# Two transformer layers with attention, MLP and product-key expert lookup

A Trainium2 kernel in Tile, and a series of changes to it. Each change is traced through the code, then its result is given.

The kernel processes 256 tokens of width 1024 as two blocks of 128 partitions. `weights` loads a unit into `raw` and splits it into a rounded part `wh` and a remainder `wl`, whose slots lie in the pools that `cycle` names; `mm3` forms a product from three matmuls. `in_line` chains matmuls and transposes in the order in which the code issues them, and `defer` with `tick` moves the transposes of finished results behind a later block of matmuls. Layer one runs two causal attentions, gating and an MLP; layer two runs a dilated attention, a spatial gate and a routing step that ranks sub-key scores and scatters gate weights into the table `gd`. All 16384 experts are then evaluated, multiplied by that table and summed into four `acc` tiles.

## The inputs

The reference program's inputs, by name, type and shape:

~~~text
x: float32 [1, 256, 1024]
positions: int32 [1, 256]
g_pre_mix: float32 [1, 1024]
w_in: float32 [1, 1024, 4256]
b_gate: float32 [1, 2048]
g_q_norm: float32 [1, 384]
w_uq: float32 [1, 384, 768]
g_kv_norm: float32 [1, 256]
w_ukv: float32 [1, 256, 1024]
w_branch_a: float32 [1, 512, 1024]
w_branch_b: float32 [1, 512, 1024]
w_out: float32 [1, 1024, 1024]
g_post_mix: float32 [1, 1024]
g_pre_mlp: float32 [1, 1024]
w_up: float32 [1, 1024, 4096]
w_down: float32 [1, 4096, 1024]
g_post_mlp: float32 [1, 1024]
norm1_g_2: float32 [1, 1024]
w_in_2: float32 [1, 1024, 2560]
ln_v_g_2: float32 [1, 512]
ln_v_b_2: float32 [1, 512]
w_spatial_2: float32 [1, 8, 128, 128]
b_spatial_2: float32 [1, 8, 128]
out_norm_a_g_2: float32 [1, 512]
out_norm_b_g_2: float32 [1, 512]
w_out_2: float32 [1, 1024, 1024]
norm2_g_2: float32 [1, 1024]
w_query_2: float32 [1, 1024, 2048]
sub_keys_2: float32 [1, 2, 128, 128]
expert_u_2: float32 [1, 16384, 1024]
expert_v_2: float32 [1, 16384, 1024]
final_norm_g_2: float32 [1024]
~~~

## The kernel

This version passes the check below.

~~~python
from contextlib import ExitStack
import numpy as np
import concourse.bass as bass
import concourse.tile as tile
from concourse import mybir
from concourse._compat import with_exitstack
F32 = mybir.dt.float32
F32R = mybir.dt.float32r
I32 = mybir.dt.int32
U32 = mybir.dt.uint32
AF = mybir.ActivationFunctionType
OP = mybir.AluOpType
AX = mybir.AxisListType
PSUM = bass.MemoryType.PSUM
DRAM = bass.MemoryType.DRAM
P = 128
S = 256
TB = 2
D = 1024
KB = 8
EPS = 1e-6
NEG = -1.0e30
LOW = -3.0e38
NE = 16384
NCHUNK = NE // P
NACT = 52
NSC = 12
QSTEPS = (13, 6)
UCOLS = 2048
C_CAUS = 0
C_DIL = C_CAUS + 256
C_R2 = C_DIL + 512
C_FREQ = C_R2 + 128
C_I50 = C_FREQ + 24
C_TOK = C_I50 + 50
C_N = C_TOK + 2
STAIR = [(0, 0, 1, 16), (16, 1, 1, 8), (24, 2, 1, 5), (29, 3, 1, 4), (33, 4, 1, 3), (36, 5, 3, 2), (42, 8, 8, 1)]
NCAND = 50
W1_BLOCKS = [(1536, 384), (1920, 288), (0, 512), (512, 512), (1024, 512)]
def constants():
    c = np.zeros((P, C_N), np.float32)
    q = np.arange(P)[:, None]
    k = np.arange(P)[None, :]
    c[:, C_CAUS + 128:C_CAUS + 256] = np.where(k <= q, 0.0, NEG)
    for tb in range(TB):
        i = tb * P + np.arange(P)[:, None]
        j = np.arange(S)[None, :]
        n = (np.abs(i - j) <= 64).astype(np.float64) + ((i - j) % 4 == 0) + ((i - j) % 16 == 0)
        c[:, C_DIL + tb * S:C_DIL + (tb + 1) * S] = np.where(n > 0, 8.0 * np.log(np.maximum(n, 1.0)), NEG)
    inv = np.float32(1.0) / (np.float32(10000.0) ** (np.arange(0, 64, 2, dtype=np.float32) / np.float32(64)))
    for tb in range(TB):
        ang = (tb * P + np.arange(P, dtype=np.float32))[:, None] * inv[None, :]
        c[:, C_R2 + tb * 64:C_R2 + tb * 64 + 32] = np.cos(ang)
        c[:, C_R2 + tb * 64 + 32:C_R2 + tb * 64 + 64] = np.sin(ang)
    for o, r in ((0, 16), (8, 32)):
        f = np.float32(500000.0) ** (-np.arange(r // 2, dtype=np.float32) * np.float32(2.0 / r))
        c[:, C_FREQ + o:C_FREQ + o + r // 2] = f
    c[:, C_I50:C_I50 + NCAND] = np.arange(NCAND)
    c[:, C_TOK] = np.arange(P)
    c[:, C_TOK + 1] = P + np.arange(P)
    return c
@with_exitstack
def block_kernel(ctx: ExitStack, tc: tile.TileContext, a, out, dbg=None):
    nc = tc.nc
    vec, act, pe, pool = nc.vector, nc.scalar, nc.tensor, nc.gpsimd
    const = ctx.enter_context(tc.tile_pool(name="const", bufs=1))
    ring = ctx.enter_context(tc.tile_pool(name="ring", bufs=1))
    small = ctx.enter_context(tc.tile_pool(name="small", bufs=4))
    hp = ctx.enter_context(tc.tile_pool(name="hp", bufs=1))
    ps = ctx.enter_context(tc.tile_pool(name="ps", bufs=1, space=PSUM))
    dram = ctx.enter_context(tc.tile_pool(name="dram", bufs=1, space=DRAM))
    xres = dram.tile([P, TB, D], F32, name="xres")
    gd = dram.tile([NE * S, 1], F32, name="gd")
    def dump(name, t):
        if dbg and name in dbg:
            for tb in range(TB):
                act.dma_start(out=dbg[name][:, tb, :], in_=t[tb])
    cycle, last_raw, last_split = [ring], [None], [None]
    count = [0, 0]
    helpers = [[vec, vec, pool]]
    def weights(name, u, pieces=(1024, 1024), engines=()):
        raw = ring.tile([P, UCOLS], F32, name="raw", bufs=3)
        last_raw[0] = nc.sync.dma_start(out=raw[:, :sum(pieces)], in_=a[name][u])
        count[0] += 1
        pl = cycle[count[0] % len(cycle)]
        got, c0 = [], 0
        for n in pieces:
            h = pl.tile([P, 1024], F32R, name="wh", bufs=2 * cycle.count(pl) if len(cycle) > 1 else 4)
            l = pl.tile([P, 1024], F32R, name="wl", bufs=2 * cycle.count(pl) if len(cycle) > 1 else 4)
            act.activation(h[:, :n], raw[:, c0:c0 + n], AF.Copy)
            count[1] += 1
            turns_ = engines or helpers[0]
            eng = turns_[count[1] % len(turns_)]
            last_split[0] = eng.tensor_tensor(l[:, :n], raw[:, c0:c0 + n], h[:, :n].bitcast(F32), op=OP.subtract)
            got.append((h, l))
            c0 += n
        return got
    def after(first, second):
        tc.add_manual_dep(second.ins, first.ins.name, mybir.DependencyInfo(
            mybir.DependencyClass.NoSync, mybir.DependencyReason.DATA), reason="issue order")
    line = [True, None]
    late = []
    def matmul(p, x, y, start, stop):
        in_line(pe.matmul(p, x, y, start=start, stop=stop))
    def in_line(i):
        if line[0]:
            if line[1] is not None:
                after(line[1], i)
            line[1] = i
    def turn(out, src):
        in_line(pe.transpose(out, src, ident))
    def defer(n, f):
        late.append([n, f])
    def tick(n=1):
        for e in late:
            e[0] -= n
        due = [e for e in late if e[0] <= 0]
        late[:] = [e for e in late if e[0] > 0]
        for e in reversed(due):
            e[1]()
    def settle():
        while late:
            tick(100)
    def mm3(p, xh, xl, yh, yl, first, last):
        matmul(p, xh, yh, first, False)
        matmul(p, xh, yl, False, False)
        matmul(p, xl, yh, False, last)
    def split(p, h, l):
        act.activation(h, p, AF.Copy)
        vec.tensor_tensor(l, p, h.bitcast(F32), op=OP.subtract)
    def acc(shape):
        return ps.tile(shape, F32, name="acc", bufs=4)
    def mid(shape):
        return ps.tile(shape, F32, name="mid", bufs=2)
    def tps(shape):
        return ps.tile(shape, F32, name="tps", bufs=2)
    def rsqrt(s0, s1=0.0):
        x, x2, y, t, z = (small.tile([P, 1], F32, name=f"rs_{n}") for n in ("x", "x2", "y", "t", "z"))
        c = 0.375 * 0.375
        vec.tensor_scalar(x, s0, EPS, s1, op0=OP.add, op1=OP.add)
        vec.tensor_scalar(y.bitcast(I32), x.bitcast(I32), -0.5, float(0x5F3759DF), op0=OP.mult, op1=OP.add)
        vec.tensor_scalar(t, y, x, y, op0=OP.mult, op1=OP.mult)
        vec.tensor_scalar(t, t, -10.0 / 3.0, t, op0=OP.add, op1=OP.mult)
        vec.tensor_scalar(y, t, 5.0, y, op0=OP.add, op1=OP.mult)
        vec.tensor_scalar(x2, x, c, None, op0=OP.mult)
        vec.tensor_scalar(t, y, x2, y, op0=OP.mult, op1=OP.mult)
        vec.tensor_scalar(z, y, c, None, op0=OP.mult)
        vec.tensor_scalar(t, t, -10.0 / 3.0, t, op0=OP.add, op1=OP.mult)
        vec.tensor_scalar(z, t, 5.0, z, op0=OP.add, op1=OP.mult)
        return z
    def rstd(srcs, junk, n):
        s = small.tile([P, 2], F32, name="ssq")
        for i, src in enumerate(srcs):
            act.activation(junk[:, i * 512:i * 512 + src.shape[1]], src, AF.Square, scale=float(n) ** -0.5,
                           accum_out=s[:, i:i + 1])
        return rsqrt(s[:, 0:1], s[:, 1:2] if len(srcs) > 1 else 0.0)
    def parts(pl=hp):
        return (pl.tile([P, TB, KB, P], F32R, name="hh"), pl.tile([P, TB, KB, P], F32R, name="hl"))
    def gain_row(pl, name, n, tag="gain"):
        g = pl.tile([P, n], F32, name=tag, bufs=2 if tag == "gain" else 1)
        ap = a[name]
        act.dma_start(out=g[:, :n], in_=bass.AP(tensor=ap.tensor, offset=ap.offset, ap=[[0, P], [1, n]]))
        return g[:, :n]
    def transpose_split(src, nk, dsth, dstl):
        for k0 in range(0, nk, 4):
            n = min(4, nk - k0)
            p = tps([P, 4, P])
            for k in range(n):
                turn(p[:, k, :], src[:, (k0 + k) * P:(k0 + k + 1) * P])
            split(p[:, :n, :], dsth[:, k0:k0 + n, :], dstl[:, k0:k0 + n, :])
    def norm_parts(wk, src, n, gain, dsth, dstl, wait):
        y = xp.tile([P, D], F32, name="ny", bufs=2)
        r = rstd([src[:, c:min(c + 512, n)] for c in range(0, n, 512)], y, n)
        for c in range(0, n, 512):
            e = min(c + 512, n)
            vec.scalar_tensor_tensor(y[:, c:e], src[:, c:e], r, gain[:, c:e], op0=OP.mult, op1=OP.mult)
        defer(wait, lambda: transpose_split(y[:, :n], n // P, dsth, dstl))
    def residual(wk, x, pp, gain):
        y = xp.tile([P, D], F32, name="ny", bufs=2)
        r = rstd(pp, y, D)
        for b in range(2):
            c = slice(b * 512, (b + 1) * 512)
            vec.scalar_tensor_tensor(y[:, c], pp[b], r, gain[:, c], op0=OP.mult, op1=OP.mult)
            vec.tensor_tensor(x[:, c], x[:, c], y[:, c], op=OP.add)
    def project(xh, xl, nk, blocks):
        for _ in projecting(xh, xl, nk, blocks):
            pass
    def projecting(xh, xl, nk, blocks, step=1):
        got = []
        for name, u0, units, w, emit, *engines in blocks:
            ws = []
            for n, pieces in enumerate(units):
                for (h, l), c in zip(weights(name, u0 + n, pieces, engines), pieces):
                    ws += [(h[:, j:j + w], l[:, j:j + w]) for j in range(0, c, w)]
            got.append((ws, w, emit))
        for tb in range(TB):
            for ws, w, emit in got:
                p = acc([P, 512])
                for k in range(nk):
                    mm3(p[:, :w], xh[:, tb, k, :], xl[:, tb, k, :], *ws[k], k == 0, k == nk - 1)
                    if k == nk - 1:
                        tick()
                        emit(tb, p[:, :w])
                    if k % step == step - 1:
                        yield
    def rows_product(xh, xl, name, done):
        ws = [w for u in range(4) for w in weights(name, u)]
        for tb in range(TB):
            pp = [acc([P, 512]) for b in range(2)]
            for k in range(KB):
                for b in range(2):
                    c = slice(b * 512, (b + 1) * 512)
                    mm3(pp[b], xh[:, tb, k, :], xl[:, tb, k, :], ws[k][0][:, c], ws[k][1][:, c], k == 0, k == KB - 1)
            tick()
            done(tb, pp)
    def station(*args):
        for _ in stations(*args):
            pass
    def stations(name, u, xh, xl, tile_, done):
        w = weights(name, u)
        p = tile_([P, 2, S])
        for n in range(2):
            for k in range(KB):
                h, l = (y[:, k * P:(k + 1) * P] for y in w[n])
                mm3(p[:, n, :], h, l, xh[:, :, k, :], xl[:, :, k, :], k == 0, k == KB - 1)
                if n == 1 and k == KB - 1:
                    tick()
                    done(u, p)
                if k % 4 == 3:
                    yield
    def rope(dst, src, cos, sin, nh, half, wk):
        c = cos.unsqueeze(1).to_broadcast([P, nh, half])
        s = sin.unsqueeze(1).to_broadcast([P, nh, half])
        x1, x2 = src[:, :, :half], src[:, :, half:]
        for d, y1, y2, op in ((dst[:, :, :half], x1, x2, OP.subtract), (dst[:, :, half:], x2, x1, OP.add)):
            t = wk.tile([P, 2, 8, 32], F32, name="rope_t", bufs=2)
            ta, tb_ = t[:, 0, :nh, :half], t[:, 1, :nh, :half]
            vec.tensor_tensor(ta, y1, c, op=OP.mult)
            vec.tensor_tensor(tb_, y2, s, op=OP.mult)
            vec.tensor_tensor(d, ta, tb_, op=op)
    def attention(wk, heads, masks, causal, filler):
        keys = [P if causal and tb == 0 else S for tb in range(TB)]
        cols = [slice(tb * keys[0], tb * keys[0] + keys[tb]) for tb in range(TB)]
        blocks = [(0, 0), (0, 1), (1, 1)] if causal else [(0, 0), (0, 1), (1, 0), (1, 1)]
        sm, po = {}, {}
        def scores_(i):
            q, k, v, scale, done = heads[i]
            p = mid([P, 512])
            s = sm[i] = wk.tile([P, 512], F32, name="at_s", bufs=3)
            m = small.tile([P, TB], F32, name="at_m")
            r = small.tile([P, TB], F32, name="at_r")
            for tb in range(TB):
                matmul(p[:, cols[tb]], q[:, tb, :], k[:, :keys[tb] // P, :], True, True)
            for tb in range(TB):
                vec.tensor_tensor_reduce(s[:, cols[tb]], p[:, cols[tb]], masks[tb], 1.0, LOW, op0=OP.add, op1=OP.max,
                                         accum_out=m[:, tb:tb + 1])
            vec.tensor_scalar(m, m, -scale, None, op0=OP.mult)
            for tb in range(TB):
                act.activation(s[:, cols[tb]], s[:, cols[tb]], AF.Exp, bias=m[:, tb:tb + 1], scale=scale,
                               accum_out=r[:, tb:tb + 1])
            vec.reciprocal(r, r)
            for tb in range(TB):
                vec.tensor_scalar(s[:, cols[tb]], s[:, cols[tb]], r[:, tb:tb + 1], None, op0=OP.mult)
        def turned(i):
            s = sm[i]
            t = tps([P, 4, P])
            for n, (kt, tb) in enumerate(blocks):
                c = cols[tb].start + kt * P
                turn(t[:, n, :], s[:, c:c + P])
            sm[i] = wk.tile([P, 4, P], F32, name="at_t", bufs=2)
            act.activation(sm[i][:, :len(blocks), :], t[:, :len(blocks), :], AF.Copy)
        def values(i):
            q, k, v, scale, done = heads[i]
            if i % 2 == 0:
                po[0] = acc([P, S])
            o, st = po[0][64 * (i % 2):64 * (i % 2) + 64], sm.pop(i)
            matmul(o, v(0), st[:, 0:2, :], True, False)
            if causal:
                matmul(o[:, P:], v(1), st[:, 2, :], False, True)
            else:
                matmul(o, v(1), st[:, 2:4, :], False, True)
            if i % 2:
                done(po[0])
        settle()
        scores_(0)
        scores_(1)
        for i in range(len(heads)):
            next(filler, None)
            turned(i)
            if i + 2 < len(heads):
                scores_(i + 2)
            next(filler, None)
            values(i)
        for _ in filler:
            pass
    def head(qT, kT, v, h, scale, done):
        return (qT(h), kT(h), lambda kt: v[:, kt, h * 64:(h + 1) * 64], scale, lambda p: done(h // 2, p))
    def heads_T(src, nblk, width, dst):
        def f():
            p = tps([P, 4, P])
            for b in range(nblk):
                turn(p[:width, b, :], src[:, b * width:(b + 1) * width])
            act.activation(dst[:width], p[:width, :nblk, :], AF.Copy)
        defer(1, f)
    def pair(t):
        return lambda h: t[64 * (h % 2):64 * (h % 2) + 64, :, h // 2, :]
    def gelu(dst, p, wk):
        c = float(np.sqrt(2.0 / np.pi))
        y = wk.tile([P, 512], F32, name="at_s", bufs=3)
        x = wk.tile([P, 4, P], F32, name="at_t", bufs=2).rearrange("p a b -> p (a b)")
        act.activation(y, p, AF.Square)
        act.activation(x, p, AF.Copy)
        vec.tensor_scalar(y, y, 0.044715, 1.0, op0=OP.mult, op1=OP.add)
        vec.tensor_tensor(y, y, x, op=OP.mult)
        act.activation(y, y, AF.Tanh, scale=c)
        vec.tensor_scalar(y, y, 0.5, 0.5, op0=OP.mult, op1=OP.add)
        vec.tensor_tensor(dst, y, x, op=OP.mult)
    p1 = ExitStack()
    xp = p1.enter_context(tc.tile_pool(name="xp", bufs=1))
    x = [xp.tile([P, D], F32, name=f"x{tb}") for tb in range(TB)]
    nc.sync.dma_start(out=x[0], in_=a["x"][0])
    g_pre = gain_row(xp, "g_pre_mix", D)
    ident = const.tile([P, P], F32, name="ident")
    act.dma_start(out=ident, in_=a["ident"])
    nc.sync.dma_start(out=x[1], in_=a["x"][1])
    b1 = ExitStack()
    wk = b1.enter_context(tc.tile_pool(name="wk1", bufs=1))
    b1b = ExitStack()
    wkb = b1b.enter_context(tc.tile_pool(name="wk1b", bufs=1, side="right"))
    hh, hl = parts()
    for tb in range(TB):
        norm_parts(wk, x[tb], D, g_pre, hh[:, tb], hl[:, tb], 1 + tb)
    tick()
    cst = xp.tile([P, C_I50], F32, name="cst")
    act.dma_start(out=cst, in_=a["consts"][:, :C_I50])
    tok = const.tile([P, C_N - C_I50], F32, name="tok")
    act.dma_start(out=tok, in_=a["consts"][:, C_I50:])
    post = const.tile([P, TB], I32, name="post")
    act.dma_start(out=post, in_=a["positions"])
    bgate = const.tile([P, 16], F32, name="bgate")
    act.dma_start(out=bgate, in_=a["b_gate"])
    gq = gain_row(wk, "g_q_norm", 384, tag="gq")
    gkv = gain_row(wk, "g_kv_norm", 256, tag="gkv")
    cqh = wkb.tile([P, TB, 4, P], F32R, name="oah")
    cql = wkb.tile([P, TB, 4, P], F32R, name="oal")
    ckh = wkb.tile([P, TB, 4, P], F32R, name="obh")
    ckl = wkb.tile([P, TB, 4, P], F32R, name="obl")
    krr = [wk.tile([P, 1, 32], F32, name=f"krr{tb}") for tb in range(TB)]
    qaT = wk.tile([P, TB, 4, P], F32, name="qaT")
    kaT = wk.tile([P, TB, 4, P], F32, name="kaT")
    va = wk.tile([P, TB, 512], F32, name="va")
    qbT = wk.tile([P, TB, 8, P], F32, name="qbT")
    kbT = wk.tile([P, TB, 8, P], F32, name="kbT")
    vb = wk.tile([P, TB, 512], F32, name="vb")
    def cnat(p):
        c = wk.tile([P, 512], F32, name="cnat", bufs=2)
        if p is not None:
            act.activation(c[:, :p.shape[1]], p, AF.Copy)
        return c
    def emit_cq(tb, p):
        c = cnat(p)
        norm_parts(wk, c[:, :384], 384, gq, cqh[:, tb], cql[:, tb], 2)
    def emit_ckv(tb, p):
        c = cnat(p)
        rope(krr[tb], c[:, 256:288].rearrange("p (h d) -> p h d", h=1), rcos[:, tb, 8:24], rsin[:, tb, 8:24], 1, 16, wk)
        norm_parts(wk, c[:, :256], 256, gkv, ckh[:, tb], ckl[:, tb], 2)
    def emit_rot(dst):
        def emit(tb, p):
            c = cnat(p)
            rope(c.rearrange("p (h d) -> p h d", h=8)[:, :, :16], p.rearrange("p (h d) -> p h d", h=8)[:, :, :16],
                 rcos[:, tb, 0:8], rsin[:, tb, 0:8], 8, 8, wk)
            heads_T(c, 4, P, dst[:, tb])
        return emit
    def emit_va(tb, p):
        act.activation(va[:, tb, :], p, AF.Copy)
    def emit_uq(b):
        def emit(tb, p):
            c = cnat(p)
            rope(c[:, :384].rearrange("p (h d) -> p h d", h=4)[:, :, 64:],
                 p.rearrange("p (h d) -> p h d", h=4)[:, :, 64:], rcos[:, tb, 8:24], rsin[:, tb, 8:24], 4, 16, wk)
            heads_T(c[:, :384], 4, 96, qbT[:, tb, 4 * b:4 * b + 4, :])
        return emit
    def emit_ukv(b):
        def emit(tb, p):
            pv = p.rearrange("p (h d) -> p h d", h=4)
            c = cnat(None)
            cv = c[:, :384].rearrange("p (h d) -> p h d", h=4)
            act.activation(cv[:, :, :64], pv[:, :, :64], AF.Copy)
            vec.tensor_copy(cv[:, :, 64:], krr[tb].to_broadcast([P, 4, 32]))
            vec.tensor_copy(vb[:, tb, b * 256:(b + 1) * 256].rearrange("p (h d) -> p h d", h=4), pv[:, :, 64:])
            heads_T(c[:, :384], 4, 96, kbT[:, tb, 4 * b:4 * b + 4, :])
        return emit
    whole = [(1024, 1024)] * 2
    project(hh, hl, KB, [(f"w_in_n{W1_BLOCKS[0][0]}", 0, [(768, 768)] * 2, 384, emit_cq)])
    posf = const.tile([P, TB], F32, name="posf")
    vec.tensor_copy(posf, post)
    rsin = const.tile([P, TB, 24], F32, name="rsin")
    rcos = const.tile([P, TB, 24], F32, name="rcos")
    ang = const.tile([P, TB, 24], F32, name="ang")
    trn = const.tile([P, TB, 24], F32, name="trn")
    hpi = const.tile([P, 1], F32, name="hpi")
    vec.memset(hpi, float(np.pi / 2))
    for tb in range(TB):
        vec.tensor_scalar(ang[:, tb, :], cst[:, C_FREQ:C_FREQ + 24], posf[:, tb:tb + 1], None, op0=OP.mult)
    vec.tensor_scalar(trn, ang, float(1.0 / (2.0 * np.pi)), 12582912.0, op0=OP.mult, op1=OP.add)
    vec.tensor_scalar(trn, trn, -12582912.0, None, op0=OP.add)
    rest = 2.0 * np.pi
    for bits in (8, 9, 9, 24):
        e = 2.0 ** (np.floor(np.log2(abs(rest))) - bits + 1)
        c = float(np.float32(np.round(rest / e) * e))
        rest -= c
        vec.scalar_tensor_tensor(ang, trn, -c, ang, op0=OP.mult, op1=OP.add)
    vec.tensor_scalar(ang, ang, 3.1415925, -3.1415925, op0=OP.min, op1=OP.max)
    act.activation(rsin, ang, AF.Sin)
    act.activation(ang, ang, AF.Abs)
    act.activation(rcos, ang, AF.Sin, scale=-1.0, bias=hpi)
    vec.tensor_scalar(bgate, bgate, 0.5, None, op0=OP.mult)
    project(hh, hl, KB, [(f"w_in_n{W1_BLOCKS[1][0]}", 0, [(576, 576)] * 2, 288, emit_ckv)])
    for b, emit in ((2, emit_rot(qaT)), (3, emit_rot(kaT)), (4, emit_va)):
        project(hh, hl, KB, [(f"w_in_n{W1_BLOCKS[b][0]}", 0, whole, 512, emit)])
    for b in range(2):
        project(ckh, ckl, 2, [("w_ukv", b, [(1024,)], 512, emit_ukv(b))])
        project(cqh, cql, 3, [("w_uq", b, [(768, 384)], 384, emit_uq(b))])
    oah = wkb.tile([P, TB, 4, P], F32R, name="oah")
    oal = wkb.tile([P, TB, 4, P], F32R, name="oal")
    obh = wkb.tile([P, TB, 4, P], F32R, name="obh")
    obl = wkb.tile([P, TB, 4, P], F32R, name="obl")
    caus = [cst[:, C_CAUS + 128:C_CAUS + 256], cst[:, C_CAUS:C_CAUS + 256]]
    gates = wkb.tile([P, 16, S], F32, name="gates")
    def out_parts(oh, ol):
        def done(n, p):
            split(p.rearrange("p (b t) -> p b t", b=TB), oh[:, :, n, :], ol[:, :, n, :])
        return done
    def gate_done(u, p):
        for n in range(2):
            act.activation(gates[:, 2 * u + n, :], p[:, n, :], AF.Tanh, scale=0.5, bias=bgate[:, 2 * u + n:2 * u + n + 1])
    def gating():
        for u in range(8):
            yield from stations("w_gate", u, hh, hl, acc, gate_done)
    def whole_head(t):
        return lambda h: t[:96, :, h, :]
    attention(wk, [head(pair(qaT), pair(kaT), va, h, 0.125, out_parts(oah, oal)) for h in range(8)]
              + [head(whole_head(qbT), whole_head(kbT), vb, h, 96.0 ** -0.5, out_parts(obh, obl)) for h in range(8)],
              caus, True, gating())
    b1.close()
    b1 = ExitStack()
    wkx = b1.enter_context(tc.tile_pool(name="wkx", bufs=1, reuse_waits="tile"))
    cycle[:] = [ring, wkx] * 2
    mh, ml = parts()
    for u in range(4):
        ws = weights("w_branch", u)
        for n in range(2):
            n8 = 2 * u + n
            pp = [mid([P, S]), mid([P, S])]
            for p, oh, ol, base in ((pp[0], oah, oal, 0), (pp[1], obh, obl, 4)):
                for k in range(4):
                    h, l = (w[:, (base + k) * P:(base + k + 1) * P] for w in ws[n])
                    mm3(p, h, l, oh[:, :, k, :], ol[:, :, k, :], k == 0, k == 3)
            ma = wkb.tile([P, S], F32, name="ma", bufs=2)
            mb = wkb.tile([P, S], F32, name="mb", bufs=2)
            vec.scalar_tensor_tensor(ma, gates[:, n8, :], 1.0, pp[0], op0=OP.add, op1=OP.mult)
            vec.scalar_tensor_tensor(mb, gates[:, 8 + n8, :], 1.0, pp[1], op0=OP.add, op1=OP.mult)
            vec.tensor_tensor(ma, ma, mb, op=OP.add)
            mv = ma.rearrange("p (b t) -> p b t", b=TB)
            act.activation(mh[:, :, n8, :], mv, AF.Copy, scale=0.5)
            vec.scalar_tensor_tensor(ml[:, :, n8, :], mv, 0.5, mh[:, :, n8, :].bitcast(F32), op0=OP.mult, op1=OP.subtract)
    b1b.close()
    b1b = ExitStack()
    wk = b1b.enter_context(tc.tile_pool(name="wkm", bufs=1, side="right", reuse_waits="tile"))
    hh, hl = parts(wk)
    gpm = gain_row(wk, "g_post_mix", D)
    gpr = gain_row(wk, "g_pre_mlp", D)
    def mixed(tb, pp):
        residual(wk, x[tb], pp, gpm)
        norm_parts(wk, x[tb], D, gpr, hh[:, tb], hl[:, tb], 1 + tb)
    rows_product(mh, ml, "w_out", mixed)
    cycle[:] = [ring, wkx, ring, wkx, wk]
    dump("x1", x)
    gpo = gain_row(xp, "g_post_mlp", D)
    g_n1 = gain_row(xp, "norm1_g", D)
    NZ = 32
    gz = gd.rearrange("(n p f) o -> n p (f o)", p=P, n=NZ)
    zero = wk.tile([P, NE * S // (P * NZ)], F32, name="zero")
    vec.memset(zero, 0.0)
    def zeros(n0, n1):
        for n in range(n0, n1):
            after(last_raw[0], nc.sync.dma_start(out=gz[n], in_=zero))
    mf = {}
    def up_done(u, p):
        r = wk.tile([P, 2, S], F32, name="mr", bufs=2)
        act.activation(r, p, AF.Relu)
        vec.tensor_tensor(r, r, r, op=OP.mult)
        mf[u] = (wk.tile([P, 2, S], F32R, name="mfh", bufs=5), wk.tile([P, 2, S], F32R, name="mfl", bufs=5))
        split(r, *mf[u])
    def down(us, pp, done=None):
        ws = {u: weights("w_down", u) for u in us}
        for tt in ([[0], [1]] if len(us) > 1 else [[0, 1]]):
            for u in us:
                for n in range(2):
                    for tb in tt:
                        t = slice(tb * P, (tb + 1) * P)
                        for b in range(2):
                            c = slice(b * 512, (b + 1) * 512)
                            mm3(pp[tb][b], mf[u][0][:, n, t], mf[u][1][:, n, t], ws[u][n][0][:, c], ws[u][n][1][:, c],
                                u + n == 0, u == 15 and n == 1)
            tick()
            if done:
                done(tt[0], pp[tt[0]])
    hn, hnl = parts()
    def mlp_done(tb, pp):
        residual(wk, x[tb], pp, gpo)
        norm_parts(wk, x[tb], D, g_n1, hn[:, tb], hnl[:, tb], 1 + tb)
    def up_first(b):
        mf[2 * b], mf[2 * b + 1] = ([wk.tile([P, 2, S], F32R, name=n, bufs=5) for n in ("mfh", "mfl")] for _ in range(2))
        def emit(tb, p):
            t = slice(tb * P, (tb + 1) * P)
            r = wk.tile([P, 2, S], F32, name="mr", bufs=2).rearrange("p a b -> p (a b)")
            act.activation(r, p, AF.Relu)
            vec.tensor_tensor(r, r, r, op=OP.mult)
            def f():
                q = tps([P, 4, P])
                for k in range(4):
                    turn(q[:, k, :], r[:, k * P:(k + 1) * P])
                for n in range(2):
                    split(q[:, 2 * n:2 * n + 2, :], mf[2 * b + n][0][:, :, t], mf[2 * b + n][1][:, :, t])
            defer(1, f)
        return emit
    project(hh, hl, KB, [("w_up_n", 2 * b, whole, 512, up_first(b)) + (pool,) * b for b in range(2)])
    pp = None
    LAST = 4
    for u in range(16):
        if u >= 3 and u + 1 < 16:
            station("w_up", u - 3, hh, hl, mid, lambda v, p: up_done(v + 4, p))
        zeros(2 * u, 2 * u + 2)
        if pp is None:
            pp = [[acc([P, 512]) for b in range(2)] for tb in range(TB)]
        if u < 16 - LAST:
            down([u], pp)
    down(range(16 - LAST, 16), pp, mlp_done)
    dump("x2", x)
    cycle[:] = [ring, wkx] * 2
    b1b.close()
    hh, hl = hn, hnl
    b2 = ExitStack()
    wk = b2.enter_context(tc.tile_pool(name="wk2", bufs=1, side="right", reuse_waits="tile"))
    qT = wk.tile([P, TB, 4, P], F32, name="qT")
    kT = wk.tile([P, TB, 4, P], F32, name="kT")
    vd = wk.tile([P, TB, 512], F32, name="vd")
    ua = wk.tile([P, TB, 512], F32, name="ua")
    vn = wk.tile([P, TB, 512], F32, name="vn")
    wsp = wk.tile([P, 8, P], F32, name="wsp")
    act.dma_start(out=wsp, in_=a["w_spatial"])
    bsp = const.tile([P, 8], F32, name="bsp")
    act.dma_start(out=bsp, in_=a["b_spatial"])
    skey = const.tile([P, 2, P], F32, name="skey")
    act.dma_start(out=skey, in_=a["sub_keys"])
    lng = gain_row(wk, "ln_v_g", 512, tag="lng")
    lnb = gain_row(wk, "ln_v_b", 512, tag="lnb")
    ong = gain_row(wk, "out_norm_g", 512, tag="ong")
    ong_t = wk.tile([P, 4], F32, name="ong_t")
    act.dma_start(out=ong_t, in_=a["out_norm_gt"])
    ones2 = wk.tile([P, 2], F32, name="ones2")
    vec.memset(ones2, 1.0)
    gn2 = gain_row(xp, "norm2_g", D)
    def emit_rot2(dst):
        def emit(tb, p):
            c = wk.tile([P, 512], F32, name="cnat", bufs=2)
            o = C_R2 + tb * 64
            rope(c.rearrange("p (h d) -> p h d", h=8), p.rearrange("p (h d) -> p h d", h=8), cst[:, o:o + 32],
                 cst[:, o + 32:o + 64], 8, 32, wk)
            heads_T(c, 4, P, dst[:, tb])
        return emit
    def emit_vd(tb, p):
        act.activation(vd[:, tb, :], p, AF.Copy)
    def emit_ua(tb, p):
        gelu(ua[:, tb, :], p, wk)
    def emit_v(tb, p):
        c = wk.tile([P, 512], F32, name="cnat", bufs=2)
        gelu(c, p, wk)
        st = small.tile([P, 6], F32, name="bn6")
        mv = small.tile([P, 2], F32, name="bn2")
        vec.bn_stats(st, c)
        vec.bn_aggr(mv, st)
        r = rsqrt(mv[:, 1:2])
        vec.tensor_scalar(c, c, mv[:, 0:1], r, op0=OP.subtract, op1=OP.mult)
        vec.tensor_tensor(c, c, lng, op=OP.mult)
        vec.tensor_tensor(vn[:, tb, :], c, lnb, op=OP.add)
    mxh, mxl = parts(wk)
    xnh, xnl = parts()
    project(hh, hl, KB, [("w_in_2", 4, whole, 512, emit_rot2(qT)), ("w_in_2", 6, whole, 512, emit_rot2(kT), pool)])
    project(hh, hl, KB, [("w_in_2", 8, whole, 512, emit_vd)])
    ssq = wk.tile([P, 2, TB], F32, name="mix_ssq")
    sq = wk.tile([P, 4, S], F32, name="mix_sq")
    def dilated(n, p):
        act.activation(sq[:, n, :], p, AF.Square)
        pv = p.rearrange("p (b t) -> p b t", b=TB)
        h, l = mxh[:, :, 4 + n, :], mxl[:, :, 4 + n, :]
        act.activation(h, pv, AF.Copy, scale=ong_t[:, n:n + 1])
        vec.scalar_tensor_tensor(l, pv, ong_t[:, n:n + 1], h.bitcast(F32), op0=OP.mult, op1=OP.subtract)
    def gated():
        for u, emit in ((2, emit_v), (0, emit_ua)):
            yield from projecting(hh, hl, KB, [("w_in_2", u, whole, 512, emit)], 2)
    attention(wk, [head(pair(qT), pair(kT), vd, h, 0.125, dilated) for h in range(8)],
              [cst[:, C_DIL + tb * S:C_DIL + (tb + 1) * S] for tb in range(TB)], False, gated())
    ws = [w for u in range(4) for w in weights("w_out_2", u)]
    ys = []
    for tb in range(TB):
        p = acc([P, 8, 64])
        for gi in range(8):
            matmul(p[:, gi, :], wsp[:, gi, :], vn[:, tb, gi * 64:(gi + 1) * 64], True, True)
        o = wk.tile([P, 512], F32, name="onat", bufs=2)
        vec.tensor_tensor(o.rearrange("p (g c) -> p g c", g=8), p, bsp.unsqueeze(2).to_broadcast([P, 8, 64]), op=OP.add)
        vec.tensor_tensor(o, o, ua[:, tb, :], op=OP.mult)
        y = xp.tile([P, D], F32, name="ny", bufs=2)
        act.activation(y[:, 512:], o, AF.Square, scale=512.0 ** -0.5, accum_out=ssq[:, 0, tb:tb + 1])
        vec.tensor_tensor(y[:, :512], o, ong, op=OP.mult)
        ys.append(y)
    p = tps([P, TB, 2])
    for tb in range(TB):
        for n in range(4):
            matmul(p[:, tb, :], sq[:, n, tb * P:(tb + 1) * P], ones2, n == 0, n == 3)
    vec.tensor_scalar(ssq[:, 1, :], p[:, :, 0], 1.0 / 512.0, None, op0=OP.mult)
    rb = [rsqrt(ssq[:, 1, tb:tb + 1]) for tb in range(TB)]
    ra = [rsqrt(ssq[:, 0, tb:tb + 1]) for tb in range(TB)]
    def mixed_half(tb, first, r):
        for b in range(2):
            c = slice(b * 512, (b + 1) * 512)
            p = acc([P, 512])
            for k in range(first, first + 4):
                mm3(p, mxh[:, tb, k, :], mxl[:, tb, k, :], ws[k][0][:, c], ws[k][1][:, c], k == first, k == first + 3)
            vec.scalar_tensor_tensor(x[tb][:, c], p, r[tb], x[tb][:, c], op0=OP.mult, op1=OP.add)
    for tb in range(TB):
        mixed_half(tb, 4, rb)
        transpose_split(ys[tb][:, :512], 4, mxh[:, tb, 0:4, :], mxl[:, tb, 0:4, :])
    for tb in range(TB):
        mixed_half(tb, 0, ra)
        tick()
        act.dma_start(out=xres[:, tb, :], in_=x[tb])
        norm_parts(wk, x[tb], D, gn2, xnh[:, tb], xnl[:, tb], 1 + tb)
    dump("x3", x)
    b2.close()
    pqs = ExitStack()
    pq = pqs.enter_context(tc.tile_pool(name="pq", bufs=1, side="right", reuse_waits="tile"))
    scattered = []
    HG = 2
    turns = [None]
    def turn_of(i):
        if turns[0] is not None:
            after(turns[0], i)
    def best16(vals, idx, src, n, first=False):
        w = pq.tile([P, P], F32, name="tk_w", bufs=2)
        i = vec.max(vals[:, 0:8], src)
        if first:
            turn_of(i)
        vec.max_index(idx[:, 0:8], vals[:, 0:8], src)
        vec.match_replace(w[:, :n], vals[:, 0:8], src, LOW)
        vec.max(vals[:, 8:16], w[:, :n])
        return vec.max_index(idx[:, 8:16], vals[:, 8:16], w[:, :n])
    halves, ranked, done = {}, {}, set()
    def scores(which, q):
        p = tps([P, 2, 2, P])
        for i in range(2):
            for n in range(2):
                matmul(p[:, i, n, :], q(i, n), skey[:, n, :], True, True)
        s = pq.tile([P, 2, 2, P], F32, name="sc", bufs=NSC // 2)
        act.activation(s, p, AF.Copy)
        for i, w in enumerate(which):
            ranked[w] = s[:, i]
    def rank(h, tb):
        if (h // HG, tb) not in halves:
            halves[h // HG, tb] = (pq.tile([P, HG, 2, 16], F32, name=f"hv{h // HG}{tb}"),
                                   pq.tile([P, HG, 2, 16], U32, name=f"hi{h // HG}{tb}"))
        hv, hi = halves[h // HG, tb]
        s = ranked.pop((h, tb))
        for n in range(2):
            i = best16(hv[:, h % HG, n, :], hi[:, h % HG, n, :], s[:, n, :], P, True)
        turns[0] = i
        done.add((h, tb))
    def query_first(b):
        def emit(tb, p):
            y = pq.tile([P, 512], F32, name="qn", bufs=1)
            act.activation(y, p, AF.Copy)
            def f():
                t = tps([P, 4, P])
                for k in range(4):
                    turn(t[:, k, :], y[:, k * P:(k + 1) * P])
                q = pq.tile([P, 4, P], F32, name="q", bufs=2)
                act.activation(q, t, AF.Copy)
                defer(1, lambda: scores([(2 * b, tb), (2 * b + 1, tb)], lambda i, n: q[:, 2 * i + n, :]))
            defer(1, f)
        return emit
    def query_done(u, p):
        q = pq.tile([P, 2, S], F32, name="q", bufs=2)
        act.activation(q, p, AF.Copy)
        defer(1, lambda: scores([(u + 4, 0), (u + 4, 1)], lambda i, n: q[:, n, i * P:(i + 1) * P]))
    def pairs(g, tb):
        hv, hi = halves[g, tb]
        hf = pq.tile([P, HG, 2, 16], F32, name="hf")
        turn_of(vec.tensor_scalar(hf[:, :, 0, :], hi[:, :, 0, :], 128.0, None, op0=OP.mult))
        turn_of(vec.tensor_copy(hf[:, :, 1, :], hi[:, :, 1, :]))
        cand = pq.tile([P, HG, NCAND], F32, name="cand")
        ecand = pq.tile([P, HG, NCAND], F32, name="ecand")
        for dst, src in ((cand, hv), (ecand, hf)):
            for o, i0, r, c in STAIR:
                turn_of(vec.tensor_tensor(dst[:, :, o:o + r * c].rearrange("p h (r c) -> p h r c", c=c),
                                          src[:, :, 0, i0:i0 + r].unsqueeze(3).to_broadcast([P, HG, r, c]),
                                          src[:, :, 1, 0:c].unsqueeze(2).to_broadcast([P, HG, r, c]), op=OP.add))
            yield
        sc = pq.tile([P, HG, 16], F32, name="sc16")
        pos = pq.tile([P, HG, 16], U32, name="pos")
        posf = pq.tile([P, HG, 16], F32, name="posf")
        ef = pq.tile([P, HG, 16], F32, name="ef")
        i50 = tok[:, :NCAND]
        for h in range(HG):
            best16(sc[:, h, :], pos[:, h, :], cand[:, h, :], NCAND)
            yield
        vec.tensor_copy(posf, pos)
        for h in range(HG):
            for k in range(16):
                junk = pq.tile([P, NCAND], F32, name="ejunk", bufs=3)
                vec.scalar_tensor_tensor(junk, i50, posf[:, h, k:k + 1], ecand[:, h, :], op0=OP.is_equal,
                                         op1=OP.mult, accum_out=ef[:, h, k:k + 1])
                if k % 8 == 7:
                    yield
        lin = pq.tile([P, HG, 16], U32, name="lin", bufs=8)
        turns[0] = vec.tensor_scalar(lin, ef, float(S), tok[:, NCAND + tb:NCAND + tb + 1], op0=OP.mult, op1=OP.add)
        gw = pq.tile([P, HG, 16], F32, name="gw", bufs=8)
        vec.tensor_tensor(gw, sc, sc[:, :, 0:1].to_broadcast([P, HG, 16]), op=OP.subtract)
        act.activation(gw, gw, AF.Exp)
        gs = pq.tile([P, HG], F32, name="gs")
        vec.tensor_reduce(gs, gw, axis=AX.X, op=OP.add)
        vec.reciprocal(gs, gs)
        vec.tensor_tensor(gw, gw, gs.unsqueeze(2).to_broadcast([P, HG, 16]), op=OP.mult)
        halves[g, tb] = (lin, gw)
        yield
    waiting = [[]]
    def scatter(h, tb):
        if waiting:
            waiting[0].append((h, tb))
            return
        lin, gw = halves[h // HG, tb]
        for k in range(16):
            d = pool.indirect_dma_start(
                out=gd, out_offset=bass.IndirectOffsetOnAxis(ap=lin[:, h % HG, k:k + 1], axis=0),
                in_=gw[:, h % HG, k:k + 1], in_offset=None, compute_op=OP.add)
            for other, o in scattered:
                if other == (h, tb) or other[1] != tb:
                    tc.declare_no_dep(d.ins, o.ins, reason="other rows of the table")
            after(pool_split[0], d)
            scattered.append(((h, tb), d))
    def routing():
        for g in range(4):
            for tb in range(TB):
                for h in range(g * HG, (g + 1) * HG):
                    while h < 8 and (h, tb) not in ranked and (h, tb) not in done:
                        yield
                    if (h, tb) in ranked:
                        rank(h, tb)
                        yield
                yield from pairs(g, tb)
                scatter(g * HG, tb)
                if tb:
                    scatter(g * HG + 1, 0)
                    scatter(g * HG + 1, 1)
                for h, t in list(ranked)[:2]:
                    rank(h, t)
                    yield
    helpers[0] = [pool]
    later = routing()
    project(xnh, xnl, KB, [("w_query_n", 2 * b, whole, 512, query_first(b)) for b in range(2)])
    for _ in range(QSTEPS[0]):
        next(later)
    for u in range(4):
        station("w_query", u, xnh, xnl, mid, query_done)
        for _ in range(QSTEPS[1]):
            next(later)
    pool_split = last_split[:]
    for h, tb in waiting.pop():
        scatter(h, tb)
    helpers[0] = [vec]
    settle()
    cycle[:] = [ring]
    b1.close()
    p1.close()
    pk = ctx.enter_context(tc.tile_pool(name="pk", bufs=1, reuse_waits="tile"))
    acts = {}
    def u_done(u, p):
        acts[u] = pk.tile([P, 2, S], F32, name="acts", bufs=NACT)
        act.activation(acts[u], p, AF.Gelu_apprx_tanh)
    def u_unit(u):
        station("expert_u", u, xnh, xnl, mid, u_done)
    NU = NCHUNK // 2
    for u in range(NACT):
        u_unit(u)
        for _ in range(2):
            next(later, None)
    for _ in later:
        pass
    pqs.close()
    pv = ctx.enter_context(tc.tile_pool(name="pv", bufs=1, reuse_waits="tile"))
    gtab = {}
    po = [[acc([P, 512]) for b in range(2)] for tb in range(TB)]
    def v_units(us, done=None):
        ws, wt = {}, {}
        for u in us:
            if u % 2 == 0:
                gtab[u // 2] = pv.tile([P, 4, S], F32, name="gtab", bufs=2)
                pool.dma_start(out=gtab[u // 2], in_=gd[u * 256 * S:(u + 2) * 256 * S].rearrange(
                    "(c p t) o -> p c (t o)", p=P, t=S))
            w = acts.pop(u)
            d = vec.tensor_tensor(w, w, gtab[u // 2][:, 2 * (u % 2):2 * (u % 2) + 2, :], op=OP.mult)
            after(last_split[0], d)
            wt[u] = (pv.tile([P, 2, S], F32R, name="ah", bufs=2), pv.tile([P, 2, S], F32R, name="al", bufs=2))
            split(w, *wt[u])
            ws[u] = weights("expert_v", u)
        for tt in ([[0], [1]] if len(us) > 1 else [[0, 1]]):
            for u in us:
                for n in range(2):
                    for tb in tt:
                        t = slice(tb * P, (tb + 1) * P)
                        for b in range(2):
                            c = slice(b * 512, (b + 1) * 512)
                            mm3(po[tb][b], wt[u][0][:, n, t], wt[u][1][:, n, t], ws[u][n][0][:, c], ws[u][n][1][:, c],
                                u + n == 0, u == NU - 1 and n == 1)
            if done:
                done(tt[0])
    fin = []
    def finish(tb):
        if not fin:
            y = hp.tile([P, TB, D], F32, name="hh")
            z = hp.tile([P, TB, D], F32, name="hl")
            pool.dma_start(out=y, in_=xres)
            ap = a["final_norm_g"]
            pool.dma_start(out=z[:, 1, :], in_=bass.AP(tensor=ap.tensor, offset=ap.offset, ap=[[0, P], [1, D]]))
            fin.extend([y, z])
        y, z, gfin = fin[0][:, tb, :], fin[1][:, 0, :], fin[1][:, 1, :]
        for b in range(2):
            c = slice(b * 512, (b + 1) * 512)
            vec.tensor_tensor(y[:, c], y[:, c], po[tb][b], op=OP.add)
        r = rstd([y[:, :512], y[:, 512:]], z, D)
        for b in range(2):
            c = slice(b * 512, (b + 1) * 512)
            vec.scalar_tensor_tensor(y[:, c], y[:, c], r, gfin[:, c], op0=OP.mult, op1=OP.mult)
            nc.sync.dma_start(out=out[tb * P:(tb + 1) * P, c], in_=y[:, c])
    for u in range(NU - 2):
        v_units([u])
        if u + NACT < NU:
            u_unit(u + NACT)
    v_units([NU - 2, NU - 1], finish)
def _cols(w, blocks, group):
    k = w.shape[0] // P
    r = w.reshape(k, P, w.shape[1])
    us = []
    for n0, n in blocks:
        for g in range(0, k, group):
            us.append(r[g:g + group, :, n0:n0 + n].transpose(1, 0, 2).reshape(P, group * n))
    return np.ascontiguousarray(np.stack(us))
def _station(w):
    k, n = w.shape[0] // P, w.shape[1] // (2 * P)
    return np.ascontiguousarray(w.reshape(k, P, n, 2, P).transpose(2, 1, 3, 0, 4).reshape(n, P, 2 * k * P))
def _rows(w):
    k = w.shape[0] // (2 * P)
    return np.ascontiguousarray(w.reshape(k, 2, P, w.shape[1]).transpose(0, 2, 1, 3).reshape(k, P, -1))
def layout(i):
    i = {k: np.asarray(v) for k, v in i.items()}
    a = {"consts": constants(), "ident": np.eye(P, dtype=np.float32)}
    a["x"] = i["x"].reshape(TB, P, D)
    a["positions"] = np.ascontiguousarray(i["positions"].reshape(TB, P).T)
    a["b_gate"] = np.ascontiguousarray(i["b_gate"].reshape(16, P).T)
    a["b_spatial"] = np.ascontiguousarray(i["b_spatial_2"][0].T)
    a["sub_keys"] = np.ascontiguousarray(i["sub_keys_2"][0].transpose(2, 0, 1))
    a["w_spatial"] = np.ascontiguousarray(i["w_spatial_2"][0].transpose(2, 0, 1))
    for n in ("g_pre_mix", "g_q_norm", "g_kv_norm", "g_post_mix", "g_pre_mlp", "g_post_mlp"):
        a[n] = i[n].reshape(1, -1)
    for n in ("norm1_g", "ln_v_g", "ln_v_b", "norm2_g", "final_norm_g"):
        a[n] = i[n + "_2"].reshape(1, -1)
    a["out_norm_g"] = i["out_norm_a_g_2"].reshape(1, -1)
    a["out_norm_gt"] = np.ascontiguousarray(i["out_norm_b_g_2"].reshape(4, P).T)
    w = i["w_in"][0]
    for n0, n in W1_BLOCKS:
        a[f"w_in_n{n0}"] = _cols(w, [(n0, n)], 4)
    a["w_gate"] = _station(w[:, 2208:])
    a["w_uq"] = _cols(i["w_uq"][0], [(0, 384), (384, 384)], 3)
    a["w_ukv"] = _cols(i["w_ukv"][0], [(0, 512), (512, 512)], 2)
    a["w_branch"] = _station(np.concatenate([i["w_branch_a"][0], i["w_branch_b"][0]], axis=0))
    a["w_out"] = _rows(i["w_out"][0])
    a["w_up_n"] = _cols(i["w_up"][0], [(0, 512), (512, 512)], 4)
    a["w_up"] = _station(i["w_up"][0][:, 1024:])
    a["w_down"] = _rows(i["w_down"][0])
    a["w_in_2"] = _cols(i["w_in_2"][0], [(512 * b, 512) for b in range(5)], 4)
    a["w_out_2"] = _rows(i["w_out_2"][0])
    a["w_query_n"] = _cols(i["w_query_2"][0], [(0, 512), (512, 512)], 4)
    a["w_query"] = _station(i["w_query_2"][0][:, 1024:])
    u = i["expert_u_2"][0].reshape(NCHUNK // 2, 2, P, KB, P)
    a["expert_u"] = np.ascontiguousarray(u.transpose(0, 4, 1, 3, 2).reshape(NCHUNK // 2, P, UCOLS))
    a["expert_v"] = _rows(i["expert_v_2"][0])
    return a
def kernel(**inputs):
    import concourse.bacc as bacc
    from concourse.bass_utils import run_bass_kernel_spmd
    nc = bacc.Bacc("TRN2", target_bir_lowering=False, num_devices=1)
    arrays, aps = {}, {}
    for n, v in layout(inputs).items():
        arrays[f"in_{n}_dram"] = v
        aps[n] = nc.dram_tensor(f"in_{n}_dram", v.shape, mybir.dt.from_np(v.dtype), kind="ExternalInput").ap()
    out = nc.dram_tensor("out_0_dram", (S, D), F32, kind="ExternalOutput").ap()
    with tile.TileContext(nc, schedule_with_timeline_sim=True) as tc:
        block_kernel(tc, aps, out)
    r = run_bass_kernel_spmd(nc, [arrays], core_ids=[0])
    return r.results[0]["out_0_dram"].reshape(1, S, D)
~~~

## The check

Each version is built for the chip and then run in the instruction-level simulator with its race detector on. The run must end, and the outputs must be finite and agree with the reference within bounds. A version can fail by a data race (a PSUM bank conflict among them), a semaphore race, a deadlock, NaN or inf, wrong values, a read of memory that it has not written, or a refusal by the build. The simulator fills memory that was never written with NaN and refuses most reads of bytes that still belong to an earlier tile. Tile gives a tile its slot at its first write; tiles of one tag take their slots in the order in which the code first writes them, while other ready work may be reordered; a deadlock over slots is found when the kernel is built.

## Change 1, to the kernel above

~~~diff
--- before.py
+++ after.py
@@ -156,10 +156,10 @@
         return rsqrt(s[:, 0:1], s[:, 1:2] if len(srcs) > 1 else 0.0)
     def parts(pl=hp):
         return (pl.tile([P, TB, KB, P], F32R, name="hh"), pl.tile([P, TB, KB, P], F32R, name="hl"))
-    def gain_row(pl, name, n, tag="gain"):
+    def gain_row(pl, name, n, tag="gain", queue=pool):
         g = pl.tile([P, n], F32, name=tag, bufs=2 if tag == "gain" else 1)
         ap = a[name]
-        act.dma_start(out=g[:, :n], in_=bass.AP(tensor=ap.tensor, offset=ap.offset, ap=[[0, P], [1, n]]))
+        queue.dma_start(out=g[:, :n], in_=bass.AP(tensor=ap.tensor, offset=ap.offset, ap=[[0, P], [1, n]]))
         return g[:, :n]
     def transpose_split(src, nk, dsth, dstl):
         for k0 in range(0, nk, 4):
@@ -242,7 +242,7 @@
         keys = [P if causal and tb == 0 else S for tb in range(TB)]
         cols = [slice(tb * keys[0], tb * keys[0] + keys[tb]) for tb in range(TB)]
         blocks = [(0, 0), (0, 1), (1, 1)] if causal else [(0, 0), (0, 1), (1, 0), (1, 1)]
-        sm, po = {}, {}
+        sm = {}
         def scores_(i):
             q, k, v, scale, done = heads[i]
             p = mid([P, 512])
@@ -267,20 +267,19 @@
             for n, (kt, tb) in enumerate(blocks):
                 c = cols[tb].start + kt * P
                 turn(t[:, n, :], s[:, c:c + P])
-            sm[i] = wk.tile([P, 4, P], F32, name="at_t", bufs=2)
+            sm[i] = wk.tile([P, 4, P], F32, name="at_t", bufs=3)
             act.activation(sm[i][:, :len(blocks), :], t[:, :len(blocks), :], AF.Copy)
         def values(i):
-            q, k, v, scale, done = heads[i]
-            if i % 2 == 0:
-                po[0] = acc([P, S])
-            o, st = po[0][64 * (i % 2):64 * (i % 2) + 64], sm.pop(i)
-            matmul(o, v(0), st[:, 0:2, :], True, False)
-            if causal:
-                matmul(o[:, P:], v(1), st[:, 2, :], False, True)
-            else:
-                matmul(o, v(1), st[:, 2:4, :], False, True)
-            if i % 2:
-                done(po[0])
+            p = acc([P, S])
+            pair_ = [(p[64 * n:64 * n + 64], heads[i + n][2], sm.pop(i + n)) for n in range(2)]
+            for o, v, st in pair_:
+                matmul(o, v(0), st[:, 0:2, :], True, False)
+            for o, v, st in pair_:
+                if causal:
+                    matmul(o[:, P:], v(1), st[:, 2, :], False, True)
+                else:
+                    matmul(o, v(1), st[:, 2:4, :], False, True)
+            heads[i][4](p)
         settle()
         scores_(0)
         scores_(1)
@@ -290,7 +289,8 @@
             if i + 2 < len(heads):
                 scores_(i + 2)
             next(filler, None)
-            values(i)
+            if i % 2:
+                values(i - 1)
         for _ in filler:
             pass
     def head(qT, kT, v, h, scale, done):
@@ -307,7 +307,7 @@
     def gelu(dst, p, wk):
         c = float(np.sqrt(2.0 / np.pi))
         y = wk.tile([P, 512], F32, name="at_s", bufs=3)
-        x = wk.tile([P, 4, P], F32, name="at_t", bufs=2).rearrange("p a b -> p (a b)")
+        x = wk.tile([P, 4, P], F32, name="at_t", bufs=3).rearrange("p a b -> p (a b)")
         act.activation(y, p, AF.Square)
         act.activation(x, p, AF.Copy)
         vec.tensor_scalar(y, y, 0.044715, 1.0, op0=OP.mult, op1=OP.add)
@@ -319,10 +319,10 @@
     xp = p1.enter_context(tc.tile_pool(name="xp", bufs=1))
     x = [xp.tile([P, D], F32, name=f"x{tb}") for tb in range(TB)]
     nc.sync.dma_start(out=x[0], in_=a["x"][0])
-    g_pre = gain_row(xp, "g_pre_mix", D)
+    g_pre = gain_row(xp, "g_pre_mix", D, queue=act)
     ident = const.tile([P, P], F32, name="ident")
-    act.dma_start(out=ident, in_=a["ident"])
-    nc.sync.dma_start(out=x[1], in_=a["x"][1])
+    nc.sync.dma_start(out=ident, in_=a["ident"])
+    pool.dma_start(out=x[1], in_=a["x"][1])
     b1 = ExitStack()
     wk = b1.enter_context(tc.tile_pool(name="wk1", bufs=1))
     b1b = ExitStack()
@@ -331,14 +331,6 @@
     for tb in range(TB):
         norm_parts(wk, x[tb], D, g_pre, hh[:, tb], hl[:, tb], 1 + tb)
     tick()
-    cst = xp.tile([P, C_I50], F32, name="cst")
-    act.dma_start(out=cst, in_=a["consts"][:, :C_I50])
-    tok = const.tile([P, C_N - C_I50], F32, name="tok")
-    act.dma_start(out=tok, in_=a["consts"][:, C_I50:])
-    post = const.tile([P, TB], I32, name="post")
-    act.dma_start(out=post, in_=a["positions"])
-    bgate = const.tile([P, 16], F32, name="bgate")
-    act.dma_start(out=bgate, in_=a["b_gate"])
     gq = gain_row(wk, "g_q_norm", 384, tag="gq")
     gkv = gain_row(wk, "g_kv_norm", 256, tag="gkv")
     cqh = wkb.tile([P, TB, 4, P], F32R, name="oah")
@@ -392,6 +384,14 @@
         return emit
     whole = [(1024, 1024)] * 2
     project(hh, hl, KB, [(f"w_in_n{W1_BLOCKS[0][0]}", 0, [(768, 768)] * 2, 384, emit_cq)])
+    cst = xp.tile([P, C_I50], F32, name="cst")
+    nc.sync.dma_start(out=cst, in_=a["consts"][:, :C_I50])
+    tok = const.tile([P, C_N - C_I50], F32, name="tok")
+    pool.dma_start(out=tok, in_=a["consts"][:, C_I50:])
+    post = const.tile([P, TB], I32, name="post")
+    pool.dma_start(out=post, in_=a["positions"])
+    bgate = const.tile([P, 16], F32, name="bgate")
+    pool.dma_start(out=bgate, in_=a["b_gate"])
     posf = const.tile([P, TB], F32, name="posf")
     vec.tensor_copy(posf, post)
     rsin = const.tile([P, TB, 24], F32, name="rsin")
@@ -549,11 +549,11 @@
     ua = wk.tile([P, TB, 512], F32, name="ua")
     vn = wk.tile([P, TB, 512], F32, name="vn")
     wsp = wk.tile([P, 8, P], F32, name="wsp")
-    act.dma_start(out=wsp, in_=a["w_spatial"])
+    pool.dma_start(out=wsp, in_=a["w_spatial"])
     bsp = const.tile([P, 8], F32, name="bsp")
-    act.dma_start(out=bsp, in_=a["b_spatial"])
+    pool.dma_start(out=bsp, in_=a["b_spatial"])
     skey = const.tile([P, 2, P], F32, name="skey")
-    act.dma_start(out=skey, in_=a["sub_keys"])
+    pool.dma_start(out=skey, in_=a["sub_keys"])
     lng = gain_row(wk, "ln_v_g", 512, tag="lng")
     lnb = gain_row(wk, "ln_v_b", 512, tag="lnb")
     ong = gain_row(wk, "out_norm_g", 512, tag="ong")
~~~

The change moves several loads to other DMA queues, loads `cst` and its neighbours later, and makes `values` issue two heads' matmuls alternately, with three `at_t` slots. Two things are to be checked: whether each head's accumulation in the shared `acc` tile survives the other head's `start=True` matmul, and whether SBUF holds the third `at_t` slot beside every pool open during each attention.

In `pair_` one head gets partitions 0 to 63 of the `acc` tile and the other gets 64 to 127. By the Trainium skill's "PSUM — Partial Sum Buffer", a first matmul clears written-bits only in the 32-partition quadrants it writes: 0 and 1 for one head, 2 and 3 for the other. Neither `start=True` touches the other head's bits, so the later matmuls accumulate.

In the first attention, `wk1` (56,064 bytes per partition) and `wk1b` (36,864) fit. When `wk2` opens, `const` takes 2,720, `ring` 57,344, `small` 1,280, `hp` 16,384, `xp` 28,256 and `wkx` 32,768, together 138,752. "SBUF — State Buffer" gives 208 KiB usable, 212,992 bytes, so at most 74,240 remain.

`wk2` needs 24,576 for `qT`, `kT`, `vd`, `ua`, `vn` and `wsp`; 6,144 for `lng`, `lnb` and `ong`; 96 for `ong_t`, `ones2` and `mix_ssq`; 16,384 for `parts(wk)`; 4,096 for `mix_sq`; 12,288 for `cnat`, `rope_t` and `onat`; 6,144 for `at_s`; and 6,144 for three `at_t` slots. That is 75,872, so the pool cannot be placed.

Verdict: the build refuses it.

Result: the version was refused by the build.

~~~text
ValueError: Not enough space for pool "wk2" with 74.09375 kb per partition, max_allocated=0 in MemoryType.SB. There was 72.34375 kb per partition left
  Pool allocated at kernel.py:545
  line 908, in kernel: block_kernel(tc, aps, out)
~~~

## Change 2, to the kernel above

~~~diff
--- before.py
+++ after.py
@@ -24,7 +24,7 @@
 NE = 16384
 NCHUNK = NE // P
 NACT = 52
-NSC = 12
+NSC = 8
 QSTEPS = (13, 6)
 UCOLS = 2048
 C_CAUS = 0
@@ -78,7 +78,7 @@
     cycle, last_raw, last_split = [ring], [None], [None]
     count = [0, 0]
     helpers = [[vec, vec, pool]]
-    def weights(name, u, pieces=(1024, 1024), engines=()):
+    def weights(name, u, pieces=(1024, 1024)):
         raw = ring.tile([P, UCOLS], F32, name="raw", bufs=3)
         last_raw[0] = nc.sync.dma_start(out=raw[:, :sum(pieces)], in_=a[name][u])
         count[0] += 1
@@ -89,8 +89,7 @@
             l = pl.tile([P, 1024], F32R, name="wl", bufs=2 * cycle.count(pl) if len(cycle) > 1 else 4)
             act.activation(h[:, :n], raw[:, c0:c0 + n], AF.Copy)
             count[1] += 1
-            turns_ = engines or helpers[0]
-            eng = turns_[count[1] % len(turns_)]
+            eng = helpers[0][count[1] % len(helpers[0])]
             last_split[0] = eng.tensor_tensor(l[:, :n], raw[:, c0:c0 + n], h[:, :n].bitcast(F32), op=OP.subtract)
             got.append((h, l))
             c0 += n
@@ -187,10 +186,10 @@
             pass
     def projecting(xh, xl, nk, blocks, step=1):
         got = []
-        for name, u0, units, w, emit, *engines in blocks:
+        for name, u0, units, w, emit in blocks:
             ws = []
             for n, pieces in enumerate(units):
-                for (h, l), c in zip(weights(name, u0 + n, pieces, engines), pieces):
+                for (h, l), c in zip(weights(name, u0 + n, pieces), pieces):
                     ws += [(h[:, j:j + w], l[:, j:j + w]) for j in range(0, c, w)]
             got.append((ws, w, emit))
         for tb in range(TB):
@@ -525,7 +524,7 @@
                     split(q[:, 2 * n:2 * n + 2, :], mf[2 * b + n][0][:, :, t], mf[2 * b + n][1][:, :, t])
             defer(1, f)
         return emit
-    project(hh, hl, KB, [("w_up_n", 2 * b, whole, 512, up_first(b)) + (pool,) * b for b in range(2)])
+    project(hh, hl, KB, [("w_up_n", 2 * b, whole, 512, up_first(b)) for b in range(2)])
     pp = None
     LAST = 4
     for u in range(16):
@@ -587,7 +586,7 @@
         vec.tensor_tensor(vn[:, tb, :], c, lnb, op=OP.add)
     mxh, mxl = parts(wk)
     xnh, xnl = parts()
-    project(hh, hl, KB, [("w_in_2", 4, whole, 512, emit_rot2(qT)), ("w_in_2", 6, whole, 512, emit_rot2(kT), pool)])
+    project(hh, hl, KB, [("w_in_2", 4, whole, 512, emit_rot2(qT)), ("w_in_2", 6, whole, 512, emit_rot2(kT))])
     project(hh, hl, KB, [("w_in_2", 8, whole, 512, emit_vd)])
     ssq = wk.tile([P, 2, TB], F32, name="mix_ssq")
     sq = wk.tile([P, 4, S], F32, name="mix_sq")
@@ -657,15 +656,13 @@
         vec.max(vals[:, 8:16], w[:, :n])
         return vec.max_index(idx[:, 8:16], vals[:, 8:16], w[:, :n])
     halves, ranked, done = {}, {}, set()
-    def scores(which, q):
-        p = tps([P, 2, 2, P])
-        for i in range(2):
-            for n in range(2):
-                matmul(p[:, i, n, :], q(i, n), skey[:, n, :], True, True)
-        s = pq.tile([P, 2, 2, P], F32, name="sc", bufs=NSC // 2)
+    def scores(h, tb, q):
+        p = tps([P, 2, P])
+        for n in range(2):
+            matmul(p[:, n, :], q[:, n, :], skey[:, n, :], True, True)
+        s = pq.tile([P, 2, P], F32, name="sc", bufs=NSC)
         act.activation(s, p, AF.Copy)
-        for i, w in enumerate(which):
-            ranked[w] = s[:, i]
+        ranked[h, tb] = s
     def rank(h, tb):
         if (h // HG, tb) not in halves:
             halves[h // HG, tb] = (pq.tile([P, HG, 2, 16], F32, name=f"hv{h // HG}{tb}"),
@@ -686,13 +683,13 @@
                     turn(t[:, k, :], y[:, k * P:(k + 1) * P])
                 q = pq.tile([P, 4, P], F32, name="q", bufs=2)
                 act.activation(q, t, AF.Copy)
-                defer(1, lambda: scores([(2 * b, tb), (2 * b + 1, tb)], lambda i, n: q[:, 2 * i + n, :]))
+                defer(1, lambda: [scores(2 * b + n, tb, q[:, 2 * n:2 * n + 2, :]) for n in range(2)])
             defer(1, f)
         return emit
     def query_done(u, p):
         q = pq.tile([P, 2, S], F32, name="q", bufs=2)
         act.activation(q, p, AF.Copy)
-        defer(1, lambda: scores([(u + 4, 0), (u + 4, 1)], lambda i, n: q[:, n, i * P:(i + 1) * P]))
+        defer(1, lambda: [scores(u + 4, tb, q[:, :, tb * P:(tb + 1) * P]) for tb in range(TB)])
     def pairs(g, tb):
         hv, hi = halves[g, tb]
         hf = pq.tile([P, HG, 2, 16], F32, name="hf")
~~~

The change computes and stores scores one head and token block at a time, in eight `sc` slots, and lets the `helpers` rotation choose the engine of every weight split. Two things are to be checked: whether each `sc` slot's `rank` can run without waiting for a later score that needs that slot, and whether the slices of `q` given to `scores` match the `ranked` keys.

The deferred calls write sixteen `sc` tiles, as (head, block): (0,0), (1,0), (2,0), (3,0), (0,1), (1,1), (4,0), (4,1), (2,1), (3,1), then both blocks of heads 5, 6 and 7. `routing` ranks in that order: its 13 first steps rank (0,0) and (1,0), run the nine steps of `pairs`, and take (2,0) and (3,0) from `list(ranked)[:2]`; later steps take (0,1), (1,1), (4,0), (4,1), (2,1), (3,1) and so on. `turn_of` ties a rank only to earlier ranks and `pairs`. With eight slots, tile k+8 waits for the rank of tile k, which needs only scores up to k. No wait points forward.

`query_first` puts half n of local head i at `q[:, 2i+n]`, so `q[:, 2 * n:2 * n + 2, :]` holds both halves of head `2 * b + n`. `query_done` holds head `u + 4` with halves in dimension one, and `tb * P:(tb + 1) * P` picks that block's tokens. Keys and slices agree. The split engine changes, but `raw`, `h` and `l` keep their tracked dependences.

Verdict: it passes the check.

Result: the version passed the check.

## Change 3, on top of change 2

~~~diff
--- before.py
+++ after.py
@@ -175,7 +175,7 @@
             vec.scalar_tensor_tensor(y[:, c:e], src[:, c:e], r, gain[:, c:e], op0=OP.mult, op1=OP.mult)
         defer(wait, lambda: transpose_split(y[:, :n], n // P, dsth, dstl))
     def residual(wk, x, pp, gain):
-        y = xp.tile([P, D], F32, name="ny", bufs=2)
+        y = wk.tile([P, D], F32, name="ny", bufs=2)
         r = rstd(pp, y, D)
         for b in range(2):
             c = slice(b * 512, (b + 1) * 512)
~~~

The change allocates the `ny` tile of `residual` from the caller's `wk` instead of `xp`, while `norm_parts` keeps its own in `xp`. Two things are to be checked: whether every access to the `ny` of `residual` is issued before `b1b.close()` ends pool `wkm`, and whether SBUF has room for two more `ny` slots in `wkm` beside all the pools open then.

`residual` issues every access to its `y` at once. `rstd` writes squares into it, then for each half a `scalar_tensor_tensor` overwrites it and a `tensor_tensor` adds it to `x`. None of this passes through `defer`. The callers `mixed` and `mlp_done` run inside `rows_product` and the last `down`, both ahead of `b1b.close()`, so the lifetime holds.

Per partition, `wkm` holds `hh` and `hl` (16,384 bytes), two `gain` slots (8,192), `zero` (4,096), two `mr` (4,096), five `mfh` and five `mfl` (20,480), and two `wh` and two `wl` (16,384): 69,632. Two `ny` slots of 4,096 raise that to 77,824.

Beside it stand `const` 2,720, `ring` 57,344, `small` 1,280, `hp` 16,384, `wkx` 32,768 and `xp` 28,256. `xp` shrinks by nothing, because `norm_parts` still takes its two `ny` slots there. These sum to 138,752. Of the about 208 KiB usable in a partition of SBUF, at most 74,240 bytes remain. `wkm` is at least 3,584 bytes too large and the build refuses it.

Verdict: the build refuses it.

Result: the version was refused by the build.

~~~text
ValueError: Not enough space for pool "wkm" with 76 kb per partition, max_allocated=0 in MemoryType.SB. There was 72.34375 kb per partition left
  Pool allocated at kernel.py:468
  line 905, in kernel: block_kernel(tc, aps, out)
~~~

## Change 4, on top of change 2

~~~diff
--- before.py
+++ after.py
@@ -637,7 +637,11 @@
         act.dma_start(out=xres[:, tb, :], in_=x[tb])
         norm_parts(wk, x[tb], D, gn2, xnh[:, tb], xnl[:, tb], 1 + tb)
     dump("x3", x)
+    cycle[:] = [ring]
     b2.close()
+    b1.close()
+    p1.close()
+    pk = ctx.enter_context(tc.tile_pool(name="pk", bufs=1, reuse_waits="tile"))
     pqs = ExitStack()
     pq = pqs.enter_context(tc.tile_pool(name="pq", bufs=1, side="right", reuse_waits="tile"))
     scattered = []
~~~

The change sets `cycle` to `[ring]`, closes `b1` and `p1`, and opens `pk` before the query phase rather than only after it. Two things are to be checked: whether the four `wh` and four `wl` slots of `ring` suffice for the weights that the two-block `w_query_n` projection keeps live, and whether `ny` in `xp` remains valid until the deferred `transpose_split` calls have read it.

With `cycle[:] = [ring]`, `weights` gives `wh` and `wl` four slots each in `ring`. The `w_query_n` projection has two blocks of `whole`, two units of two 1024-column pieces each, so it asks for eight `wh` and eight `wl`. `projecting` requests all of them before its first matmul, and then loops `for tb in range(TB)` outside `for ws, w, emit in got`.

Block 0 fills the four slots. Its tiles are read again at `tb` 1, so none is free before then. `in_line` fixes the order: block 0 at `tb` 0, block 1 at `tb` 0, block 0 at `tb` 1. Block 1's first matmul reads a fifth `wh`; that tile needs a slot of block 0; the slot is freed by block 0's matmuls at `tb` 1; those stand behind block 1's matmul on the line. The circle is closed.

The `tb` 1 transposes of `ny` are issued at this projection's second `tick`, after `p1.close()`. Only `acts` of `pk` takes those bytes, and its first write follows `expert_u` matmuls later on the line, so `ny` itself stays intact. The slots decide: deadlock.

Verdict: it deadlocks.

Result: the version deadlocked.

~~~text
DeadlockException: Deadlock detected!
Tile wh_5169 (needed by I-5171, InstActivation from kernel.py::90) is waiting for a slot of tag 'wh' (without tag= or offset=, a tile's tag is its name) of pool 'ring' (bufs=4); all of that tag's slots are held by wh_5149, wh_5153, wh_5159, wh_5163.
Tile hl_13961 (needed by I-13963, InstDMACopy from kernel.py::835) is waiting for a slot of tag 'hl' (without tag= or offset=, a tile's tag is its name) of pool 'hp' (bufs=1); all of that tag's slots are held by hl_4103.
Tile hh_13960 (needed by I-13962, InstDMACopy from kernel.py::833) is waiting for a slot of tag 'hh' (without tag= or offset=, a tile's tag is its name) of pool 'hp' (bufs=1); all of that tag's slots are held by hh_4102.
[cut]
~~~
